# A change to a kernel

A Trainium2 kernel in Tile. Each change is traced through the code before it is run; then its result is given, and at the end why.

## The inputs

From the reference program:

~~~python
D_MODEL = 1024
BATCH = 1
SEQ = 1024
DEPTH = 2
MIX_WIDTH = D_MODEL
POOL_WIDTH = D_MODEL // 4
SG_WIDTH = D_MODEL // 4
SB_WIDTH = D_MODEL // 2
POOL_WINDOWS = (2, 4, 8, 16)
N_POOL_GROUPS = len(POOL_WINDOWS)
POOL_GW = POOL_WIDTH // N_POOL_GROUPS
CHUNK = 128
SG_HEADS = 4
SG_HD = SG_WIDTH // SG_HEADS
SB_HD = 64
SB_HEADS = SB_WIDTH // SB_HD
Q_BLOCK = 128
IN_COLS = POOL_WIDTH + 2 * SG_WIDTH + 3 * SB_WIDTH
D_FF = 4 * D_MODEL
EPS = 1e-6
kernel_name = "hybrid_pool_sgmlp_stickbreak_block"
_drawn_inputs = setup_inputs
def setup_inputs(seed: int = 0) -> dict:
    key = jax.random.key(seed)
    ks = jax.random.split(key, 16)
    f32 = jnp.float32
    nrm = lambda k, shape, s: jax.random.normal(k, shape, f32) * s
    return {
        "x": jax.random.normal(ks[0], (BATCH, SEQ, D_MODEL), f32),
        "norm1": 1.0 + nrm(ks[1], (DEPTH, D_MODEL), 0.02),
        "w_in": nrm(ks[2], (DEPTH, D_MODEL, IN_COLS), D_MODEL ** -0.5),
        "pool_w": nrm(ks[3], (DEPTH, N_POOL_GROUPS, POOL_GW, POOL_GW), POOL_GW ** -0.5),
        "pool_scale": 1.0 + nrm(ks[4], (DEPTH, POOL_WIDTH), 0.02),
        "sg_norm": 1.0 + nrm(ks[5], (DEPTH, SG_WIDTH), 0.02),
        "sg_w": nrm(ks[6], (DEPTH, SG_HEADS, CHUNK, CHUNK), 0.5 * CHUNK ** -0.5),
        "sg_b": 1.0 + nrm(ks[7], (DEPTH, SG_HEADS, CHUNK), 0.1),
        "w_out": nrm(ks[8], (DEPTH, MIX_WIDTH, D_MODEL), MIX_WIDTH ** -0.5),
        "norm2": 1.0 + nrm(ks[9], (DEPTH, D_MODEL), 0.02),
        "w_up": nrm(ks[10], (DEPTH, D_MODEL, D_FF), D_MODEL ** -0.5),
        "w_down": nrm(ks[11], (DEPTH, D_FF, D_MODEL), 0.5 * D_FF ** -0.5),
        "final_norm": 1.0 + nrm(ks[12], (D_MODEL,), 0.02),
    }
def setup_inputs(seed=0):
    import zlib
    import numpy as np
    out = dict(_drawn_inputs(seed))
    spreads = {}
    factors = {'norm1': 3.154, 'pool_scale': 6.15, 'sg_norm': 8.0, 'norm2': 4.087, 'final_norm': 2.892}
    for name, (base, spread) in spreads.items():
        noise = np.random.default_rng([zlib.crc32(name.encode()), seed]).standard_normal(out[name].shape)
        drawn = base * np.exp(spread * noise) if base else spread * noise
        out[name] = __import__('jax').numpy.asarray(drawn.astype(out[name].dtype))
    for name, factor in factors.items():
        out[name] = (out[name] * factor).astype(out[name].dtype)
    return out
~~~

## The kernel

This version passes the check below.

~~~python
from contextlib import ExitStack
import concourse.bass as bass
import concourse.tile as tile
from concourse import mybir
from concourse.masks import make_identity
F32 = mybir.dt.float32
F32R = mybir.dt.float32r
AF = mybir.ActivationFunctionType
ALU = mybir.AluOpType
PSUM = bass.MemoryType.PSUM
NOSYNC = mybir.DependencyClass.NoSync
P = 128
S = 1024
D = 1024
KT = D // P
CH = 512
NB = S // P
DEPTH = 2
NFT = 32
GRP = 4
NS = 4
NA = 8
NBIG = 4
BLK = (15, 11, 7, 3)
POOL_STEPS = 8
POOL_FROM = 22
PACED = 24
W_EARLY = 400
EVAC_EARLY = 400
TAIL = ((1, 0, 512), (0, 0, 256), (0, 256, 256))
OUT_POOL = (2, 5, 6)
EPS = 1e-6
WINDOWS = ((2, 4), (8, 16))
PADW = 16
GELU_A = 0.044715
GELU_B = 1.5957691216057308
ISQ = 0.125
C_N1 = 0
C_N2 = C_N1 + DEPTH * KT
C_NF = C_N2 + DEPTH * KT
C_PS = C_NF + KT
C_IC = C_PS + DEPTH * 2
C_END = C_IC + 2 * PADW
def trunk_kernel(tc, xT, w_in, w_out, w_up, w_down, pool_w, sgw, sgb, sgn, cst, outT):
    nc = tc.nc
    with ExitStack() as ctx:
        per = ctx.enter_context(tc.tile_pool(name="per", bufs=1))
        pps = ctx.enter_context(tc.tile_pool(name="pps", bufs=1, space=PSUM))
        ident = per.tile([P, P], F32, name="ident")
        make_identity(nc, ident)
        ones = per.tile([P, 2], F32, name="ones")
        nc.vector.memset(ones, 1.0)
        mhalf = per.tile([P, 4], F32, name="mhalf")
        nc.vector.memset(mhalf, -0.5)
        warm = per.tile([P, 2], F32, name="warm")
        nc.scalar.activation(warm, ones, AF.Sigmoid)
        cs = per.tile([P, C_END], F32, name="cs")
        nc.sync.dma_start(cs, cst)
        uid = [0]
        def nm(s):
            uid[0] += 1
            return f"{s}_{uid[0]}"
        def t512(tag, bufs, dt=F32, pool=None):
            return (pool or per).tile([P, CH], dt, tag=tag, name=nm(tag), bufs=bufs)
        def tmp():
            return t512("tmp", 4)
        def psj():
            return pps.tile([P, CH], F32, tag="pj", name=nm("pj"), bufs=2)
        misc = [None]
        def psm():
            return misc[0]()
        xh, xl, rbc, rst = {}, {}, {}, {}
        acc = {}
        def early(n):
            return tc.high_priority(offset=n)
        def split(hi, lo, src):
            nc.scalar.copy(hi, src)
            nc.vector.tensor_sub(lo, src, hi.bitcast(F32))
        def put_x(k, c, src, gain):
            g = cs[:, gain + k : gain + k + 1]
            h = t512("xh", 16, F32R)
            nc.scalar.activation(h, src, AF.Copy, scale=g)
            lo = t512("xl", 16, F32R)
            nc.vector.scalar_tensor_tensor(
                out=lo, in0=src, scalar=g, in1=h.bitcast(F32), op0=ALU.mult, op1=ALU.subtract
            )
            xh[k, c], xl[k, c] = h, lo
        def add_sq(k, c, src, two=None):
            if k == 0:
                acc[c] = []
            new = len(acc[c]) <= int(two is not None)
            if new:
                acc[c].append(t512("th", 2, F32, two) if acc[c] else t512("rbc", 3))
            a = acc[c][k % len(acc[c])]
            sq = a if new else tmp()
            if two is None or k % 2:
                nc.scalar.activation(sq, src, AF.Square)
            else:
                nc.gpsimd.tensor_mul(sq, src, src)
            if not new:
                (nc.vector if two is not None and k % 2 else nc.gpsimd).tensor_add(a, a, sq)
        def rms_col(c):
            rst[c] = inv_rms([[a[:, b * P : (b + 1) * P] for a in acc[c]] for b in range(4)])
        def inv_rms(blocks):
            ps = psm()
            n = len(blocks)
            for b, parts in enumerate(blocks):
                for i, a in enumerate(parts):
                    nc.tensor.matmul(ps[:, 2 * b : 2 * b + 2], a, ones, start=i == 0, stop=i == len(parts) - 1)
            r = per.tile([P, 4], F32, tag="rst", name=nm("rst"), bufs=4)
            nc.vector.tensor_scalar(
                out=r[:, 0:n], in0=ps[:, 0 : 2 * n].rearrange("p (b two) -> p b two", two=2)[:, :, 0],
                scalar1=1.0 / D, scalar2=EPS, op0=ALU.mult, op1=ALU.add,
            )
            nc.gpsimd.tensor_tensor(out=r[:, 0:n], in0=r[:, 0:n], in1=mhalf[:, 0:n], op=ALU.pow)
            return r
        def rms_row(c):
            rbc[c] = bcast(rst[c], 4)
        def bcast(r, n):
            pb = psm()
            for b in range(n):
                nc.tensor.matmul(pb[:, b * P : (b + 1) * P], r[:, b : b + 1].broadcast_to([P, P]), ident, start=True, stop=True)
            bc = t512("rbc", 3)
            nc.scalar.copy(bc[:, 0 : n * P], pb[:, 0 : n * P])
            return bc
        def rms(*cs_):
            for c in cs_:
                rms_col(c)
            for c in cs_:
                rms_row(c)
        def load_w(src, pool=None, tag="w", bufs=2):
            raw = per.tile([P, D], F32, tag="raw", name=nm("raw"), bufs=2)
            pool = pool or per
            h = pool.tile([P, D], F32R, tag=tag + "h", name=nm(tag + "h"), bufs=bufs)
            lo = pool.tile([P, D], F32R, tag=tag + "l", name=nm(tag + "l"), bufs=bufs)
            nc.sync.dma_start(raw, src)
            with early(W_EARLY):
                split(h, lo, raw)
            return h, lo
        pace = []
        def mm3(ps, wx, first, last):
            n = len(wx)
            for i, ((ah, al), (bh, bl)) in enumerate(wx):
                mm = nc.tensor.matmul(ps, ah, bh, start=first and i == 0, stop=False)
                if pace and first and i == 0:
                    tc.add_manual_dep(
                        mm.ins, pace.pop(), mybir.DependencyInfo(NOSYNC, mybir.DependencyReason.DATA), reason="pace"
                    )
                nc.tensor.matmul(ps, ah, bl, start=False, stop=False)
                nc.tensor.matmul(ps, al, bh, start=False, stop=last and i == n - 1)
        def proj(w, c, bank=None):
            ps = (bank or psj)()
            mm3(
                ps,
                [((w[0][:, k * P : (k + 1) * P], w[1][:, k * P : (k + 1) * P]), (xh[k, c], xl[k, c])) for k in range(KT)],
                True, True,
            )
            return ps
        def proj_tok(w2, c, o, out):
            for k in range(KT):
                xs_ = tuple(t[k, c][:, o * P : (o + 1) * P] for t in (xh, xl))
                ws_ = tuple(t[:, (k % 4) * 256 : (k % 4 + 1) * 256] for t in w2[k // 4])
                mm3(out, [(xs_, ws_)], k == 0, k == KT - 1)
        def tok_steps(w2, start, evac):
            bank = []
            def step(c, o):
                if o == 0:
                    start(c)
                if o % 2 == 0:
                    bank.append(psj())
                out = bank[-1][:, (o % 2) * 256 : (o % 2) * 256 + 256]
                proj_tok(w2, c, o, out)
                with early(EVAC_EARLY):
                    evac(c, o, out)
                if (c, o) == (0, 3):
                    prefetch()
            return [lambda c=c, o=o: step(c, o) for c in (1, 0) for o in range(4)]
        xd = ctx.enter_context(tc.tile_pool(name="xd", bufs=1, space=bass.MemoryType.DRAM))
        xres = {}
        for k in range(KT):
            for c in (1, 0):
                xres[0, k, c] = xT[k * P : (k + 1) * P, c * CH : (c + 1) * CH]
                xres[1, k, c] = xd.tile([P, CH], F32, tag=f"xd{k}{c}", name=f"xd_{k}_{c}")
        order = []
        for l in range(DEPTH):
            order += [w_in[l, i] for i in (4, 0, 12, 13, 5, 1, 6, 2, 14, 15, 7, 3, 8, 9, 16, 17, 10, 11)]
            order += [w_out[l, i] for i in (4, 5, 6, 7, 0, 1, 2, 3)]
            order += [w_up[l, i] for i in range(NFT)]
        ready = []
        def prefetch():
            if order:
                ready.append(load_w(order.pop(0)))
        def next_w(ahead=True):
            if not ready:
                prefetch()
            w = ready.pop(0)
            if ahead:
                prefetch()
            return w
        def next_two():
            return [next_w(False), next_w(False)]
        for l in range(DEPTH):
            yp = tc.tile_pool(name=f"yp{l}", bufs=1, side="right", reuse_waits="tile")
            yp_ = yp.__enter__()
            yatt, pa, xg, xu = {}, [], {}, {}
            arp = tc.tile_pool(name=f"ar{l}", bufs=1, side="right", reuse_waits="tile")
            ar = arp.__enter__()
            with (
                tc.tile_pool(name=f"at{l}", bufs=1, reuse_waits="tile") as at,
                tc.tile_pool(name=f"ap{l}", bufs=1, space=PSUM, reuse_waits="tile") as ap,
            ):
                misc[0] = lambda: ap.tile([P, CH], F32, tag="t", name=nm("t"), bufs=2)
                v2, kx, qh, ql = {}, {}, {}, {}
                HI = (slice(0, 64), slice(64, 128))
                LO = (slice(64, 128), slice(0, 64))
                def v_steps(hf):
                    w2 = []
                    def start(c):
                        if not w2:
                            w2.extend(next_two())
                        for pr in (2 * hf, 2 * hf + 1):
                            v2[pr, c] = (at if pr == 3 else ar).tile(
                                [P, 4, 2, P], F32R, tag=("v0", "v1", "v0", "v3")[pr], name=nm("v"), bufs=2
                            )
                    def evac(c, o, ps):
                        for i in range(2):
                            t = v2[2 * hf + i, c]
                            p3 = ps[:, i * P : (i + 1) * P].rearrange("p (h d) -> p h d", h=2)
                            sc = rst[c][:, o : o + 1]
                            nc.scalar.activation(t[:, o, :, 0:64], p3, AF.Copy, scale=sc)
                            nc.vector.scalar_tensor_tensor(
                                out=t[:, o, :, 64:128], in0=p3, scalar=sc,
                                in1=t[:, o, :, 0:64].bitcast(F32), op0=ALU.mult, op1=ALU.subtract,
                            )
                    return tok_steps(w2, start, evac)
                def k_evac(pr, c, ps):
                    t = tmp()
                    nc.vector.tensor_mul(t, ps, rbc[c])
                    for h in range(2):
                        kt = t512(f"kx{pr % 2}", 4, F32R, at if pr % 2 else ar)
                        nc.scalar.copy(kt[HI[h]], t[HI[h]])
                        nc.vector.tensor_sub(kt[LO[h]], t[HI[h]], kt[HI[h]].bitcast(F32))
                        kx[pr, h, c] = kt
                def q_evac(pr, c, ps):
                    t = tmp()
                    nc.vector.tensor_mul(t, ps, rbc[c])
                    qlo = t512("ql", 2, F32R, at)
                    for h in range(2):
                        qt = t512("qh", 4, F32R, at)
                        nc.scalar.copy(qt[HI[h]], t[HI[h]])
                        nc.gpsimd.tensor_scalar(
                            out=qt[LO[h]], in0=t[HI[h]], scalar1=1.0, scalar2=0.0, op0=ALU.mult, op1=ALU.add
                        )
                        nc.vector.tensor_sub(qlo[HI[h]], t[HI[h]], qt[HI[h]].bitcast(F32))
                        qh[pr, h, c] = qt
                    ql[pr, c] = qlo
                def qk_steps(pr):
                    w = []
                    def step(c, evac, new):
                        if new:
                            w.append(next_w())
                        ps = proj(w[-1], c)
                        with early(EVAC_EARLY):
                            evac(pr, c, ps)
                    return [
                        lambda c=c, evac=evac: step(c, evac, c == 1) for evac in (k_evac, q_evac) for c in (1, 0)
                    ]
                def sticks(pr, h, i):
                    c, o = divmod(i, 4)
                    qs = slice(o * P, (o + 1) * P)
                    prev, res = None, {}
                    for kc in ((0, 1) if c == 0 else (1,)):
                        lo = o * P if kc == c else 0
                        w = CH - lo
                        z = ap.tile([P, CH], F32, tag="z", name=nm("z"), bufs=3)
                        kt = kx[pr, h, kc]
                        nc.tensor.matmul(z[:, 0:w], qh[pr, h, c][:, qs], kt[:, lo:CH], start=True, stop=False)
                        mm = nc.tensor.matmul(z[:, 0:w], ql[pr, c][HI[h], qs], kt[HI[h], lo:CH], start=False, stop=True)
                        last_qk[0] = mm.ins.name
                        s = t512("s", NS, F32, at)
                        a = t512("a", NA, F32, at)
                        nc.scalar.activation(s[:, lo:CH], z[:, 0:w], AF.Sigmoid, scale=-ISQ)
                        nc.scalar.activation(a[:, lo:CH], z[:, 0:w], AF.Sigmoid, scale=ISQ)
                        if prev is None:
                            for t, fill in ((s, 1.0), (a, 0.0)):
                                nc.gpsimd.affine_select(
                                    out=t[:, lo : lo + P], in_=t[:, lo : lo + P], pattern=[[1, P]],
                                    compare_op=ALU.is_gt, fill=fill, base=0, channel_multiplier=-1,
                                )
                        else:
                            nc.gpsimd.tensor_mul(a[:, 0:1], a[:, 0:1], prev[:, CH - 1 : CH])
                        sl = s[:, lo:CH]
                        nc.vector.tensor_tensor_scan(
                            sl, sl, sl, 1.0 if prev is None else prev[:, CH - 1 : CH], ALU.mult, ALU.bypass
                        )
                        nc.gpsimd.tensor_mul(a[:, lo + 1 : CH], a[:, lo + 1 : CH], s[:, lo : CH - 1])
                        prev = s
                        res[kc] = a
                    return res
                def attend(pr, c, j, h, aw):
                    po = ap.tile([P, CH], F32, tag="av", name=nm("av"), bufs=1)
                    kbs = [2 * j + 1, 2 * j] + list(range(2 * j + 2, NB))
                    for u in range(0, len(kbs), 2):
                        pt = ap.tile([P, CH], F32, tag="t", name=nm("t"), bufs=2)
                        wd, spans = 0, []
                        for kb in kbs[u : u + 2]:
                            b0 = wd
                            for qq in range(2):
                                if kb < 2 * j + qq:
                                    continue
                                kc, ko = divmod(kb, 4)
                                nc.tensor.transpose(pt[:, wd : wd + P], aw[qq][kc][:, ko * P : (ko + 1) * P], ident)
                                wd += P
                            spans.append((kb, b0, wd))
                        th = t512("th", 2, F32R, at)
                        nc.scalar.copy(th[:, 0:wd], pt[:, 0:wd])
                        tl = t512("tl", 2, F32R, at)
                        nc.vector.tensor_sub(tl[:, 0:wd], pt[:, 0:wd], th[:, 0:wd].bitcast(F32))
                        for kb, b0, b1 in spans:
                            vv = v2[pr, kb // 4][:, kb % 4, h, :]
                            out = po[:, 0 : b1 - b0]
                            nc.tensor.matmul(out, vv, th[:, b0:b1], start=kb == kbs[0], stop=False)
                            nc.tensor.matmul(out, vv, tl[:, b0:b1], start=False, stop=kb == kbs[-1])
                    if (pr, c) not in yatt:
                        yatt[pr, c] = t512("y", 8, F32, yp_)
                    ysl = slice((j % 2) * 256, (j % 2) * 256 + 256)
                    yt = at.tile([P, 256], F32, tag="yt", name=nm("yt"), bufs=2)
                    nc.scalar.copy(yt[HI[h]], po[LO[h], 0:256])
                    nc.vector.tensor_add(yatt[pr, c][HI[h], ysl], po[HI[h], 0:256], yt[HI[h]])
                last_qk = [None]
                xs = {}
                def load_x(c, ks):
                    for k in ks:
                        xs[k, c] = t512(*(("a", NA) if len(xs) % 12 < 8 else ("s", NS)), F32, at)
                        nc.sync.dma_start(xs[k, c], xres[0, k, c])
                def use_x(c):
                    for k in range(KT):
                        put_x(k, c, xs[k, c], C_N1)
                    for k in range(KT):
                        add_sq(k, c, xs[k, c], at)
                if l == 0:
                    load_x(1, range(1))
                    prefetch()
                    load_x(1, range(1, 4))
                    prefetch()
                    load_x(1, range(4, 8))
                    use_x(1)
                    load_x(0, range(8))
                wkq = next_two()
                pkq = [ap.tile([P, CH], F32, tag="z", name=nm("z"), bufs=3) for _ in range(2)]
                for k in range(KT):
                    for w, ps in zip(wkq, pkq):
                        mm3(ps, [(tuple(t[:, k * P : (k + 1) * P] for t in w), (xh[k, 1], xl[k, 1]))], k == 0, k == KT - 1)
                if l == 0:
                    rms(1)
                    use_x(0)
                    rms(0)
                else:
                    rms(1, 0)
                k_evac(0, 1, pkq[0])
                q_evac(0, 1, pkq[1])
                units = [(pr, c, j, h) for pr in range(4) for c, j in ((1, 3), (1, 2), (0, 1), (0, 0)) for h in range(2)]
                fill = {}
                def spread(steps, lo, hi):
                    cost = [BLK[units[n][2]] for n in range(lo, hi)]
                    done, tot = 0, 0
                    for n in range(lo, hi):
                        tot += cost[n - lo]
                        upto = -(-len(steps) * tot // sum(cost))
                        fill.setdefault(n, []).extend(steps[done:upto])
                        done = upto
                vs = v_steps(0)
                def p0_step(i):
                    ps = proj(wkq[i], 0)
                    with early(EVAC_EARLY):
                        (k_evac, q_evac)[i](0, 0, ps)
                    prefetch()
                p0 = [lambda: p0_step(0), lambda: p0_step(1)]
                def pool_steps():
                    w = []
                    def step(i, c):
                        if c == 1:
                            w.append(next_w())
                            pa.append(ar.tile([P, S], F32, tag="v1", name=nm("pa"), bufs=2))
                        ps = proj(w[-1], c)
                        with early(EVAC_EARLY):
                            nc.vector.tensor_mul(pa[i][:, c * CH : (c + 1) * CH], ps, rbc[c])
                    return [lambda i=i, c=c: step(i, c) for i in range(2) for c in (1, 0)]
                def gate_v_steps():
                    w2 = []
                    def start(c):
                        if not w2:
                            w2.extend(next_two())
                        for hf in range(2):
                            xg[c, hf] = t512("kx0", 4, F32, ar)
                    def evac(c, o, ps):
                        nc.scalar.activation(
                            xg[c, o // 2][:, (o % 2) * 256 : (o % 2) * 256 + 256], ps, AF.Copy,
                            scale=rst[c][:, o : o + 1],
                        )
                    return tok_steps(w2, start, evac)
                def gate_u_steps():
                    w, t = [], []
                    def step(pr, c):
                        if c == 1:
                            w.append(next_w())
                            t.append(ar.tile([P, S], F32, tag="v0", name=nm("xu"), bufs=2))
                        xu[pr, c] = t[pr][:, c * CH : (c + 1) * CH]
                        ps = proj(w[-1], c)
                        with early(EVAC_EARLY):
                            nc.vector.tensor_mul(xu[pr, c], ps, rbc[c])
                    return [lambda pr=pr, c=c: step(pr, c) for pr in range(2) for c in (1, 0)]
                fill[0] = p0 + vs[0:4]
                fill[2] = vs[4:6]
                fill[3] = vs[6:8]
                spread(qk_steps(1), 4, 8)
                spread(qk_steps(2), 8, 16)
                vs = v_steps(1)
                fill[15] += vs[0:2]
                fill[16] = vs[2:4]
                spread(vs[4:8], 17, 20)
                spread(qk_steps(3), 19, 24)
                rest = pool_steps() + gate_v_steps() + gate_u_steps()
                spread(rest[0:POOL_STEPS], POOL_FROM, 32)
                pend = None
                for n, (pr, c, j, h) in enumerate(units):
                    aw = [sticks(pr, h, 2 * j + e) for e in range(2)]
                    if pend is not None:
                        attend(*pend)
                    for f in fill.get(n, ()):
                        if n >= PACED:
                            pace[:] = [last_qk[0]]
                        f()
                        pace.clear()
                    pend = (pr, c, j, h, aw)
                attend(*pend)
                for f in rest[POOL_STEPS:]:
                    f()
            pop = tc.tile_pool(name=f"po{l}", bufs=1, space=PSUM, reuse_waits="tile")
            pop_ = pop.__enter__()
            def pso():
                return pop_.tile([P, CH], F32, tag="po", name=nm("po"), bufs=4)
            def psg():
                return pop_.tile([P, CH], F32, tag="pg", name=nm("pg"), bufs=2)
            misc[0] = psg
            yq = tc.tile_pool(name=f"yq{l}", bufs=1, side="right", reuse_waits="tile")
            yq_ = yq.__enter__()
            yh, yl = {}, {}
            def split_y(half):
                for k in range(4):
                    for c in (1, 0):
                        if half == 1:
                            src = yatt[k, c]
                        elif k < 2:
                            src = pa[k][:, c * CH : (c + 1) * CH]
                        else:
                            src = xu[k - 2, c]
                        h, lo = t512("yh", 8, F32R, yq_), t512("yl", 8, F32R, yq_)
                        split(h, lo, src)
                        yh[4 * half + k, c], yl[4 * half + k, c] = h, lo
            def out_proj(half, evac):
                for mp in range(4):
                    w = next_w()
                    for me in range(2):
                        m = 2 * mp + me
                        for c in (1, 0):
                            ps = pso()
                            mm3(
                                ps,
                                [
                                    (
                                        tuple(t[:, (me * 4 + k) * P : (me * 4 + k + 1) * P] for t in w),
                                        (yh[4 * half + k, c], yl[4 * half + k, c]),
                                    )
                                    for k in range(4)
                                ],
                                True, True,
                            )
                            evac(m, c, ps)
            x1 = {}
            def first(m, c, ps):
                xr = tmp()
                nc.sync.dma_start(xr, xres[l, m, c])
                x1[m, c] = t512("xh", 16)
                nc.vector.tensor_add(x1[m, c], ps, xr)
            with tc.tile_pool(name=f"mx{l}", bufs=1, reuse_waits="tile") as mx:
                def big(dt=F32):
                    return mx.tile([P, S], dt, tag="big", name=nm("big"), bufs=NBIG)
                pw = tmp()[:, 0:256].rearrange("p (i d) -> p i d", i=2)
                nc.gpsimd.memset(pw, 0.0)
                for g in range(4):
                    r = slice((g % 2) * 64, (g % 2) * 64 + 64)
                    nc.sync.dma_start(pw[r, g // 2, r], pool_w[l, g])
                pwh = mx.tile([P, 2, P], F32R, name="pwh")
                nc.scalar.copy(pwh, pw)
                pwl = mx.tile([P, 2, P], F32R, name="pwl")
                nc.vector.tensor_sub(pwl, pw, pwh.bitcast(F32))
                for i in range(2):
                    a = pa[i]
                    cur, wdw = a, 1
                    sums = {}
                    while wdw < WINDOWS[i][1]:
                        rows = slice(64, 128) if 2 * wdw == WINDOWS[i][1] else slice(0, 128)
                        nx = big()
                        ln = S - wdw
                        nc.gpsimd.tensor_add(nx[rows, 0:ln], cur[rows, 0:ln], cur[rows, wdw:S])
                        nc.vector.tensor_copy(nx[rows, ln:S], cur[rows, ln:S])
                        cur = nx
                        wdw *= 2
                        sums[wdw] = cur
                    E0 = S - PADW
                    for e in range(2):
                        rows = slice(64 * e, 64 * e + 64)
                        win = WINDOWS[i][e]
                        sm = sums[win]
                        ic = cs[rows, C_IC + i * PADW : C_IC + (i + 1) * PADW]
                        nc.vector.tensor_mul(sm[rows, E0:S], sm[rows, E0:S], ic)
                        nc.vector.tensor_sub(a[rows, E0:S], sm[rows, E0:S], a[rows, E0:S])
                        nc.vector.scalar_tensor_tensor(
                            out=a[rows, 0:E0], in0=sm[rows, 0:E0], scalar=1.0 / win, in1=a[rows, 0:E0],
                            op0=ALU.mult, op1=ALU.subtract,
                        )
                    dh = big(F32R)
                    nc.scalar.copy(dh, a)
                    dl = big(F32R)
                    nc.vector.tensor_sub(dl, a, dh.bitcast(F32))
                    psc = cs[:, C_PS + 2 * l + i : C_PS + 2 * l + i + 1]
                    for c in (1, 0):
                        csl = slice(c * CH, (c + 1) * CH)
                        ps = psg()
                        mm3(ps, [((pwh[:, i, :], pwl[:, i, :]), (dh[:, csl], dl[:, csl]))], True, True)
                        nc.scalar.activation(a[:, csl], ps, AF.Copy, scale=psc)
                sw = tmp().rearrange("p (h t) -> p h t", h=4)
                nc.sync.dma_start(sw, sgw[l])
                nc.gpsimd.affine_select(
                    out=sw, in_=sw, pattern=[[0, 4], [-1, P]], compare_op=ALU.is_ge, fill=0.0,
                    base=0, channel_multiplier=1,
                )
                swh = mx.tile([P, 4, P], F32R, name="swh")
                nc.scalar.copy(swh, sw)
                swl = mx.tile([P, 4, P], F32R, name="swl")
                nc.vector.tensor_sub(swl, sw, swh.bitcast(F32))
                sb = mx.tile([P, 2, P], F32, name="sb")
                nc.sync.dma_start(sb, sgb[l])
                gn = mx.tile([P, 256], F32, name="gn")
                nc.sync.dma_start(gn, sgn[l].partition_broadcast(P))
                def gelu(dst, src, t):
                    nc.gpsimd.tensor_mul(t, src, src)
                    nc.gpsimd.tensor_scalar(out=t, in0=t, scalar1=GELU_A, scalar2=1.0, op0=ALU.mult, op1=ALU.add)
                    nc.gpsimd.tensor_mul(t, t, src)
                    nc.scalar.activation(t, t, AF.Sigmoid, scale=GELU_B)
                    nc.vector.tensor_mul(dst, src, t)
                for c in (1, 0):
                    t = big()
                    ss = mx.tile([P, 4], F32, tag="ss", name=nm("ss"), bufs=2)
                    for hf in range(2):
                        x = xg[c, hf]
                        th = t[:, hf * CH : (hf + 1) * CH]
                        gelu(x, x, th)
                        for o in range(2):
                            sl = slice(o * 256, (o + 1) * 256)
                            nc.scalar.activation(
                                th[:, sl], x[:, sl], AF.Square, accum_out=ss[:, 2 * hf + o : 2 * hf + o + 1]
                            )
                    nc.vector.tensor_scalar(out=ss, in0=ss, scalar1=1.0 / 256, scalar2=EPS, op0=ALU.mult, op1=ALU.add)
                    nc.gpsimd.tensor_tensor(out=ss, in0=ss, in1=mhalf, op=ALU.pow)
                    vh, vl = big(F32R), big(F32R)
                    for hf in range(2):
                        x = xg[c, hf]
                        for o in range(2):
                            sl = slice(o * 256, (o + 1) * 256)
                            nc.vector.scalar_tensor_tensor(
                                out=x[:, sl], in0=x[:, sl], scalar=ss[:, 2 * hf + o : 2 * hf + o + 1], in1=gn,
                                op0=ALU.mult, op1=ALU.mult,
                            )
                        split(vh[:, hf * CH : (hf + 1) * CH], vl[:, hf * CH : (hf + 1) * CH], x)
                    for pr in range(2):
                        u = xu[pr, c]
                        gelu(u, u, t512("gt", 3, F32, mx))
                        g = t512("gt", 3, F32, mx)
                        for b2 in range(2):
                            ps = psg()
                            for e in range(2):
                                o = 2 * b2 + e
                                vs = slice(o * 256 + pr * P, o * 256 + pr * P + P)
                                rhs = tuple(
                                    w_[:, 2 * pr : 2 * pr + 2, :].rearrange("p h t -> p (h t)") for w_ in (swh, swl)
                                )
                                mm3(ps[:, 256 * e : 256 * e + 256], [((vh[:, vs], vl[:, vs]), rhs)], True, True)
                            p4 = ps.rearrange("p (b h t) -> p b h t", b=2, h=2)
                            for h in range(2):
                                rows = slice(64 * h, 64 * h + 64)
                                nc.vector.tensor_add(
                                    g[rows, 256 * b2 : 256 * b2 + 256].rearrange("p (b t) -> p b t", b=2),
                                    p4[rows, :, h, :],
                                    sb[rows, pr, :].unsqueeze(1).broadcast_to([64, 2, P]),
                                )
                        nc.gpsimd.tensor_mul(u, u, g)
                split_y(1)
                out_proj(1, first)
            xap = tc.tile_pool(name=f"xa{l}", bufs=1, reuse_waits="tile")
            xap_ = xap.__enter__()
            xa = {}
            def second(m, c, ps):
                xa[m, c] = t512("xa", 16, F32, xap_)
                nc.vector.tensor_add(xa[m, c], ps, x1[m, c])
                put_x(m, c, xa[m, c], C_N2 + l * KT)
                add_sq(m, c, xa[m, c])
            split_y(0)
            out_proj(0, second)
            yq.__exit__(None, None, None)
            arp.__exit__(None, None, None)
            yp.__exit__(None, None, None)
            misc[0] = psg
            def finish(c, t, n, parts):
                nb = n // P
                bc = bcast(inv_rms([[a[:, b * P : (b + 1) * P] for a in parts] for b in range(nb)]), nb)[:, 0:n]
                per_dma = CH // n
                for k0 in range(0, KT, per_dma):
                    o = t512("xh", 16)
                    for e in range(per_dma):
                        k = k0 + e
                        x = xa[k, c][:, t : t + n]
                        oe = o[:, e * n : (e + 1) * n]
                        g = cs[:, C_NF + k : C_NF + k + 1]
                        if k % 8 in OUT_POOL:
                            nc.gpsimd.tensor_scalar(out=oe, in0=x, scalar1=g, scalar2=0.0, op0=ALU.mult, op1=ALU.add)
                            nc.gpsimd.tensor_mul(oe, oe, bc)
                        else:
                            nc.vector.scalar_tensor_tensor(out=oe, in0=x, scalar=g, in1=bc, op0=ALU.mult, op1=ALU.mult)
                    dst = outT[k0 * P : (k0 + per_dma) * P, c * CH + t : c * CH + t + n]
                    (nc.sync, nc.scalar)[k0 // per_dma % 2].dma_start(
                        dst.rearrange("(k p) t -> p k t", p=P), o.rearrange("p (k t) -> p k t", k=per_dma)
                    )
            with tc.tile_pool(name=f"ml{l}", bufs=1, reuse_waits="tile") as ml:
                rms(1, 0)
                for g in range(NFT // GRP):
                    last = g == NFT // GRP - 1
                    ah, al = {}, {}
                    for f in range(GRP):
                        w = next_w()
                        for c in (1, 0):
                            ps = proj(w, c, pso if (g, f) == (0, 1) else None)
                            r = tmp()
                            nc.vector.scalar_tensor_tensor(
                                out=r, in0=ps, scalar=0.0, in1=rbc[c], op0=ALU.max, op1=ALU.mult
                            )
                            h = t512("ah", 8, F32R, ml)
                            nc.scalar.activation(h, r, AF.Square)
                            nc.gpsimd.tensor_mul(r, r, r)
                            lo = t512("al", 8, F32R, ml)
                            nc.vector.tensor_sub(lo, r, h.bitcast(F32))
                            ah[f, c], al[f, c] = h, lo
                    wd = [load_w(w_down[l, g * GRP + f], ml, "d", 4) for f in range(GRP)]
                    if last and l == DEPTH - 1:
                        mcs = [(m, c, t, n) for c, t, n in TAIL for m in range(KT)]
                    else:
                        mcs = [(m, c, 0, CH) for m in range(KT) for c in (1, 0)]
                    for m, c, t, n in mcs:
                        ps = pso()[:, 0:n]
                        msl = slice(m * P, (m + 1) * P)
                        ts = slice(t, t + n)
                        mm3(
                            ps,
                            [((wd[f][0][:, msl], wd[f][1][:, msl]), (ah[f, c][:, ts], al[f, c][:, ts])) for f in range(GRP)],
                            True, True,
                        )
                        x = xa[m, c][:, ts]
                        nc.vector.tensor_add(x, ps, x)
                        if last and l < DEPTH - 1:
                            put_x(m, c, x, C_N1 + (l + 1) * KT)
                            nc.sync.dma_start(xres[l + 1, m, c], x)
                            add_sq(m, c, x)
                        elif last:
                            sq = t512("xl", 16, F32)[:, 0:n]
                            nc.scalar.activation(sq, x, AF.Square)
                            if m == 0:
                                sums = sq
                            elif m < KT - 1:
                                nc.gpsimd.tensor_add(sums, sums, sq)
                            else:
                                finish(c, t, n, (sums, sq))
            xap.__exit__(None, None, None)
            pop.__exit__(None, None, None)
def _layout(i):
    import numpy as np
    f = lambda a: np.ascontiguousarray(a)
    x = i["x"]
    w_in = i["w_in"]
    L = w_in.shape[0]
    def mtiles(w):
        r, c = w.shape[1:]
        return w.reshape(L, r // P, P, c // P, P).transpose(0, 3, 2, 1, 4).reshape(L, c // P, P, r)
    def vtiles(w):
        c = w.shape[2]
        return w.reshape(L, 2, 4, P, c // 256, 256).transpose(0, 4, 1, 3, 2, 5).reshape(L, c // 128, P, 1024)
    out = {}
    out["xT"] = f(x[0, ::-1].T)
    out["w_in"] = f(np.concatenate([
        mtiles(w_in[:, :, 768:1280]),
        mtiles(w_in[:, :, 1280:1792]),
        mtiles(w_in[:, :, 0:256]),
        mtiles(w_in[:, :, 256:512]),
        vtiles(w_in[:, :, 1792:2304]),
        vtiles(w_in[:, :, 512:768]),
    ], axis=1))
    wo = i["w_out"].reshape(L, 2, 4, P, 4, 2, P)
    out["w_out"] = f(wo.transpose(0, 1, 4, 3, 5, 2, 6).reshape(L, 8, P, 1024))
    out["w_up"] = f(mtiles(i["w_up"]))
    out["w_down"] = f(i["w_down"].reshape(L, NFT, P, D))
    out["pool_w"] = f(i["pool_w"])
    out["sgw"] = f(i["sg_w"][:, :, ::-1, ::-1].transpose(0, 3, 1, 2))
    sgb = i["sg_b"][:, :, ::-1].reshape(L, 2, 2, 1, P)
    out["sgb"] = f(np.broadcast_to(sgb, (L, 2, 2, 64, P)).transpose(0, 2, 3, 1, 4).reshape(L, P, 2, P))
    out["sgn"] = f(i["sg_norm"])
    col = lambda a: a.reshape(-1, P).T
    ic = np.empty((P, 2, PADW), np.float32)
    t = np.arange(PADW)[::-1] + 1
    for a in range(2):
        for e in range(2):
            ic[64 * e : 64 * e + 64, a] = 1.0 / np.minimum(t, WINDOWS[a][e])
    out["cst"] = f(np.concatenate([
        col(i["norm1"]), col(i["norm2"]), col(i["final_norm"]), col(i["pool_scale"]), ic.reshape(P, -1),
    ], axis=1))
    return out
def kernel(**inputs):
    import numpy as np
    import concourse.bacc as bacc
    from concourse.bass_utils import run_bass_kernel_spmd
    arrs = _layout({k: np.asarray(v) for k, v in inputs.items()})
    nc = bacc.Bacc("TRN2", target_bir_lowering=False, num_devices=1)
    arrays, args = {}, []
    for name, a in arrs.items():
        arrays[f"in_{name}"] = a
        args.append(nc.dram_tensor(f"in_{name}", a.shape, mybir.dt.from_np(a.dtype), kind="ExternalInput").ap())
    args.append(nc.dram_tensor("out_T", (D, S), F32, kind="ExternalOutput").ap())
    with tile.TileContext(nc, schedule_with_timeline_sim=True) as tc:
        trunk_kernel(tc, *args)
    r = run_bass_kernel_spmd(nc, [arrays], core_ids=[0])
    return r.results[0]["out_T"].T[::-1][None].copy()
~~~

## The check

Each version is built for the chip and then run in the instruction-level simulator with its race detector on. The run must end, and the outputs must be finite and agree with the reference within bounds. A version can fail by a data race, a semaphore race, a deadlock, NaN or inf, wrong values, a read of memory that it has not written, or a refusal by the build. The simulator fills memory that was never written with NaN and refuses most reads of bytes that still belong to an earlier tile. Tile gives a tile its slot at its first write; tiles of one tag take their slots in the order in which the code first writes them, while other ready work may be reordered; a deadlock over slots is found when the kernel is built. The race detector takes semaphore waits and drains, with what follows from them, as order. Queue order serves between TensorE's matmuls and transposes, except in the row-tile case below; on another engine it does not order a compute instruction's write after an earlier compute instruction's read, whatever the distance. It also counts as data races, when nothing orders them, two engines on one PSUM bank and 32-partition quadrant, reads included; two matmuls from different row tiles of one tiling mode into one bank and quadrant; and two Pool instructions in which different Q7 cores both read or both write the same 16 partitions, the cores being counted from each operand's start partition. A wait on an engine's compute instruction covers its earlier compute instructions. Most reads of SBUF or PSUM bytes last written under another tensor's name are refused, padding included.

## Change 1, to the kernel above

~~~diff
--- before.py
+++ after.py
@@ -90,7 +90,7 @@
                 acc[c] = []
             new = len(acc[c]) <= int(two is not None)
             if new:
-                acc[c].append(t512("th", 2, F32, two) if acc[c] else t512("rbc", 3))
+                acc[c].append(t512("rbc", 2) if two is None else t512("th" if acc[c] else "tl", 2, F32, two))
             a = acc[c][k % len(acc[c])]
             sq = a if new else tmp()
             if two is None or k % 2:
@@ -120,7 +120,7 @@
             pb = psm()
             for b in range(n):
                 nc.tensor.matmul(pb[:, b * P : (b + 1) * P], r[:, b : b + 1].broadcast_to([P, P]), ident, start=True, stop=True)
-            bc = t512("rbc", 3)
+            bc = t512("rbc", 2)
             nc.scalar.copy(bc[:, 0 : n * P], pb[:, 0 : n * P])
             return bc
         def rms(*cs_):
@@ -213,6 +213,10 @@
                 v2, kx, qh, ql = {}, {}, {}, {}
                 HI = (slice(0, 64), slice(64, 128))
                 LO = (slice(64, 128), slice(0, 64))
+                for h in range(2):
+                    for c in (1, 0):
+                        ql[h, c] = at.tile([P, CH], F32R, name=nm("ql"))
+                        nc.gpsimd.memset(ql[h, c][LO[h]].bitcast(F32), 0.0)
                 def v_steps(hf):
                     w2 = []
                     def start(c):
@@ -244,16 +248,14 @@
                 def q_evac(pr, c, ps):
                     t = tmp()
                     nc.vector.tensor_mul(t, ps, rbc[c])
-                    qlo = t512("ql", 2, F32R, at)
                     for h in range(2):
                         qt = t512("qh", 4, F32R, at)
                         nc.scalar.copy(qt[HI[h]], t[HI[h]])
                         nc.gpsimd.tensor_scalar(
                             out=qt[LO[h]], in0=t[HI[h]], scalar1=1.0, scalar2=0.0, op0=ALU.mult, op1=ALU.add
                         )
-                        nc.vector.tensor_sub(qlo[HI[h]], t[HI[h]], qt[HI[h]].bitcast(F32))
+                        nc.vector.tensor_sub(ql[h, c][HI[h]], t[HI[h]], qt[HI[h]].bitcast(F32))
                         qh[pr, h, c] = qt
-                    ql[pr, c] = qlo
                 def qk_steps(pr):
                     w = []
                     def step(c, evac, new):
@@ -275,7 +277,7 @@
                         z = ap.tile([P, CH], F32, tag="z", name=nm("z"), bufs=3)
                         kt = kx[pr, h, kc]
                         nc.tensor.matmul(z[:, 0:w], qh[pr, h, c][:, qs], kt[:, lo:CH], start=True, stop=False)
-                        mm = nc.tensor.matmul(z[:, 0:w], ql[pr, c][HI[h], qs], kt[HI[h], lo:CH], start=False, stop=True)
+                        mm = nc.tensor.matmul(z[:, 0:w], ql[h, c][:, qs], kt[:, lo:CH], start=False, stop=True)
                         last_qk[0] = mm.ins.name
                         s = t512("s", NS, F32, at)
                         a = t512("a", NA, F32, at)
~~~

### Trace

1. The hunks.
- H1, `add_sq`: with `two` given, the first accumulator moves from "rbc" in `per` to "tl" (2 bufs, pool `at`). With `two is None` it stays "rbc", now 2 bufs.
- H2, `bcast`: "rbc" goes from 3 to 2 bufs.
- H3: four persistent `ql[h, c]` tiles, [128, 512] F32R in `at`. A GpSimd memset zeroes the `LO[h]` half through `.bitcast(F32)`.
- H4, `q_evac`: `tensor_sub` writes `ql[h, c][HI[h]]`; tag "ql" is gone.
- H5, `sticks`: the second matmul contracts over 128 partitions, `ql[h, c][:, qs]` against `kt[:, lo:CH]`, same PSUM tag "z".

2. "tl" in layer 0. Can the accumulators starve?
- `use_x(1)`: k=0 takes "tl" slot A, k=1 takes "th" slot A.
- `rms(1)` reads both in the `inv_rms` matmuls, which frees them.
- `use_x(0)` takes slot B of each and `rms(0)` reads them.
- `attend` asks for "tl" later. The shape is [128, 512] at 4 bytes either way, so slot size is unchanged. Two tiles on two slots need no wait.

3. "rbc" with 2 slots, layer 0 attention. `rms_row(1)` takes slot 0 and `rms_row(0)` slot 1. Nothing else takes the tag until `second`. The last readers are the `tensor_mul(xu[pr, c], ps, rbc[c])` lines in `gate_u_steps`.

4. "rbc" at `second`. At m=0, `acc[1]` and `acc[0]` each need a slot held by an attention `rbc`. Those readers are all traced earlier and depend on nothing in `second`, so the slots free.
- `rms(1, 0)` runs `rms_col(1)` and `rms_col(0)` before either `rms_row`. Each `acc[c]` is released after its four `inv_rms` matmuls.
- `rms_row(1)`: the ScalarE copy into `bc` waits for a slot. The matmuls that release the accumulators need PSUM "pg" (2 bufs). Order of "pg" tiles: ps(1), ps(0), pb(1), pb(0). ps(1) is freed by `tensor_scalar(out=r...)`, which needs only an "rst" slot (4 bufs). pb(1) follows, and `bc` finds `acc[1]` released. The chain runs forward only.

5. "rbc" at the end of the layer 0 MLP, g=7. `add_sq(0, 1, x)` and `add_sq(0, 0, x)` need both slots, held by the MLP's `rbc[1]` and `rbc[0]`. Their last readers are `scalar_tensor_tensor(out=r, in0=ps, ..., in1=rbc[c])` for f=0..3 of g=7. The x that `add_sq` squares comes from `mm3` over `ah[f, c]`, which itself depends on those reads for its c. For c=1 the slot needed may be freed by its own chain, and for c=0 likewise. No cycle forms. Layer 1's `rms(1, 0)` repeats step 4 with PSUM tag "t" (2 bufs).

6. "rbc" in `finish`, layer 1. Three `bcast` calls for TAIL (1,0,512), (0,0,256), (0,256,256). The first two take the slots of the MLP `rbc`, whose readers precede. The third waits for the first `bc`, read by eight output multiplies into "xh" tiles. Those do not depend on the third piece. It closes as a plain wait.

7. Values of H5. `kt` holds k_hi on `HI[h]` and k_lo on `LO[h]`, both written in `k_evac`. `ql[h, c]` holds q_lo on `HI[h]` and 0 on `LO[h]`. The product is q_lo·k_hi + 0·k_lo, equal to the old term, with k_lo finite. Both halves of `ql` are written under its own name before the first `sticks`: the memset at the top, then `q_evac(0, 1, ...)` before unit 0 and `p0_step(1)` in `fill[0]` before unit 4. The memsets run once per layer, inside the `with`. Both matmuls into `z` now span all 128 rows, so no row-tile pair remains.

8. Does `ql[h, c]` get overwritten before its readers are traced? The old `ql[pr, c]` was a fresh tile per pair; the new one is overwritten in program order. Units: n = 8·pr + 0..3 use c=1, 8·pr + 4..7 use c=0. Fill n runs after `sticks` of unit n. Steps are [k1, k0, q1, q0]. `BLK[j]`: j=3 gives 3, j=2 gives 7, j=1 gives 11, j=0 gives 15.
- `spread(qk_steps(1), 4, 8)`: costs 11, 11, 15, 15, sum 52. upto = ceil(44/52)=1, ceil(88/52)=2, ceil(148/52)=3, 4. So q1 lands at n=6 and q0 at n=7. Pair 0's last c=1 read is unit 3 and last c=0 read is unit 7, traced before fill 7. First reads by pair 1 are units 8 and 12. Safe.
- `spread(qk_steps(2), 8, 16)`: costs 3, 3, 7, 7, 11, 11, 15, 15; running 3, 6, 13, 20, 31, 42, 57, 72. upto = 1, 1, 1, 2, 2, 3, 4, 4. So k1 at n=8, k0 at n=11, q1 at n=13, q0 at n=14.

9. Following n=14. q1 at n=13 is safe, since pair 1's c=1 reads end at unit 11. q0 at n=14 runs `q_evac(2, 0, ps)`, whose loop `for h in range(2)` writes both `ql[0, 0]` and `ql[1, 0]` with pair 2's q_lo. Unit 15 is (pr=1, c=0, j=0, h=1). Its `sticks(1, 1, 0)` and `sticks(1, 1, 1)` read `ql[1, 0][:, qs]` after that write. `qh[1, 1, 0]` is still pair 1's tile, keyed by pr. Tile orders the read after the write, so this is no race: unit 15 multiplies pair 2's q_lo with pair 1's k_hi. In the old code `ql[2, 0]` waited for the slot of `ql[1, 0]` and unit 15 read the correct tile.

10. Pair 3: `spread(qk_steps(3), 19, 24)`, costs 7, 11, 11, 15, 15; running 7, 18, 29, 44, 59. upto = 1, 2, 2, 3, 4. q1 at n=22, q0 at n=23, after unit 23's `sticks`. Safe. The stale read is confined to one head, query blocks 0 and 1, in both layers.

11. How large is the error? q_lo = t − round_F32R(t). The Trainium skill does not say how many mantissa bits a float32r write keeps. With gain 3.154, q and k have standard deviation near 3.15. If q_lo is about 2^-12 of q, the wrong term is roughly sqrt(2·64)·3.15²·2^-13·0.125, near 2e-3 in the logit, on 256 tokens of one head of eight. With coarser rounding it grows in proportion; with no rounding in the simulator q_lo is zero and the fault vanishes. The kernel's three-matmul scheme points to bounds tight enough to notice the low terms. The bounds themselves are not printed.

12. Is there a new cycle from the write at n=14? The VectorE write waits on earlier matmul reads of `ql[·, 0]` (units 12 to 14). Unit 15 now waits for that write, and the `tensor_sub` reads `qt`, a "qh" tile (4 bufs). Allocation order: (0,c1)×2, (0,c0)×2, (1,c1)×2, (1,c0)×2, (2,c1)×2, (2,c0)×2. At n=14, `qh[2,0,0]` takes the slot of `qh[1,0,0]`, last read by unit 14. `qh[2,1,0]` needs a slot while live tiles are `qh[1,1,0]`, `qh[2,0,1]`, `qh[2,1,1]`, `qh[2,0,0]`: all four slots.

13. Following that wait. `qh[1,1,0]` is released only after unit 15's first matmuls, four of them: (i=0, kc=0), (0,1), (1,0), (1,1), each into its own "z" tile, 3 bufs. Each `z` is released after its sigmoids, which follow the second matmul, which reads `ql[1, 0]`, which waits on `tensor_sub`, which waits on `qh[2,1,0]`'s slot. The fourth first matmul needs a fourth `z` slot and never gets one. The other three "qh" tiles are read by units 16 onward, whose `z` tiles come later in tag order. So no "qh" slot frees. This corrects step 9: the stale read is never reached, because the slots form a cycle.

14. Build legality. `ql` grows from 4 KiB to 8 KiB per partition and "rbc" shrinks by 2 KiB, net +2 KiB; the total cannot be formed reliably. The memsets start at partitions 64 or 0 on distinct tiles. An F32-typed write into a tile consumed as F32R is new; the Trainium skill does not say whether it is refused.

15. Weighing. The cycle "qh" slot → `tensor_sub` into `ql[1, 0]` → unit 15's second matmul → "z" release → fourth first matmul → `qh[1,1,0]` release holds on every schedule and should be found at build. A refusal over space or the F32 memset is possible and could come earlier. Wrong values rank last, hidden behind the cycle. The forecast is a deadlock.

Verdict before the run: it deadlocks (chance of passing: 4 in 100).

### Result

The version deadlocked.

~~~text
DeadlockException: Deadlock detected!
Tile z_429_2012 (needed by I-2013, InstMatmult from kernel.py::279) is waiting for a slot of tag 'z' of pool 'ap0' (bufs=3); all of that tag's slots are held by z_420_1976, z_423_1989, z_426_1999.
Tile qh_419_1972 (needed by I-1973, InstTensorCopy from kernel.py::253) is waiting for a slot of tag 'qh' of pool 'at0' (bufs=4); all of that tag's slots are held by qh_273_1351, qh_391_1845, qh_392_1849, qh_418_1968.
Tile kx1_546_2683 (needed by I-2684, InstTensorCopy from kernel.py::245) is waiting for a slot of tag 'kx1' of pool 'at0' (bufs=4); all of that tag's slots are held by kx1_185_965, kx1_213_1087, kx1_522_2575, kx1_523_2578.
Tile pa_605_2913 (needed by I-2939, InstTensorTensor from kernel.py::389) is waiting for a slot of tag 'v1' of pool 'ar0' (bufs=2); all of that tag's slots are held by v_112_477, v_139_678.
Tile pj_634_3067 (needed by I-3068, InstMatmult from kernel.py::144) is waiting for a slot of tag 'pj' of pool 'pps' (bufs=2); all of that tag's slots are held by pj_606_2914, pj_607_2940.
Tile wh_639_3103 (needed by I-3106, InstTensorCopy from kernel.py::77) is waiting for a slot of tag 'wh' of pool 'per' (bufs=2); all of that tag's slots are held by wh_518_2543, wh_603_2908.
Tile raw_819_4004 (needed by I-4007, InstDMACopy from kernel.py::136) is waiting for a slot of tag 'raw' of pool 'per' (bufs=2); all of that tag's slots are held by raw_638_3102, raw_721_3457.
If the tiles on a line above must be live at the same time, raise bufs= for their tag or give some of them another tag.
  line 739, in kernel: with tile.TileContext(nc, schedule_with_timeline_sim=True) as tc:
~~~

## Trying a fix

Steps 12 and 13 found this cycle. `z_429` is unit 15's fourth `z`, behind `z_420`, `z_423` and `z_426`; `qh_419` is `qh[2,1,0]`, waiting for `qh_273`, which is `qh[1,1,0]`. The q0 step of pair 2 must follow unit 15's `sticks`.

~~~diff
--- before.py
+++ after.py
@@ -417,5 +417,7 @@
                 fill[3] = vs[6:8]
                 spread(qk_steps(1), 4, 8)
-                spread(qk_steps(2), 8, 16)
+                qk2 = qk_steps(2)
+                spread(qk2[0:3], 8, 15)
+                fill[15] = qk2[3:4]
                 vs = v_steps(1)
                 fill[15] += vs[0:2]
~~~

Three steps over costs 3, 3, 7, 7, 11, 11, 15 (sum 57) still land at n=8, 11 and 13. q0 now runs in `fill[15]`, before `vs[0:2]`, so unit 15 reads pair 1's `ql[1, 0]` and frees its `qh` without waiting. Pairs 1 and 3 already write after their last readers. Weight order is unchanged. The main risk is a later refusal of the F32 memset into a tile that F32R matmuls read; space is a smaller one. Chance of passing: 66 in 100.

The patched version passed the check.

The run confirms that with `fill[15] = qk2[3:4]` the slots no longer form a cycle, and that the F32 memset is accepted; the patched version was not run on a chip. It cures the fault. It gives up q0's place in unit 14's fill, so that projection is traced behind unit 15's `sticks`. The change's other hunks stay, but no run tested one alone.

## Why change 1 failed

A slot frees only after all of its tile's readers have run; the rule comes from the code and the message. An overwrite traced before a reader makes that reader wait, so the overwrite must not itself need a slot whose release waits for that reader. Here `qh_273` frees only after unit 15's fourth first matmul, which needs one of the three "z" slots that are held until unit 15's reads of `ql[1, 0]` have run. In the passing kernel the same "qh" wait stands, but unit 15 read its own `ql`, keyed by pair, so the wait ended.

On a chip. The build stops while the instructions are being ordered, so no program exists and nothing reaches a chip.

The trace in hindsight. Step 13 decided it, on the slot count of step 12. Step 9 is false as written where it has unit 15 multiply pair 2's q_lo with pair 1's k_hi, since that matmul is never scheduled; step 13 withdraws it. The stale read in the last sentence of step 10 falls with it. In the patched version that read is gone too, because q0 is traced after unit 15's `sticks`; its size in step 11 rested on a guessed rounding and was not run. The patched version keeps "rbc" at 2 bufs and the "tl" accumulator, which agrees with steps 2 to 6. It also keeps the memset through `.bitcast(F32)` into an F32R tile and the four persistent `ql` tiles, so the check accepts the write and the space that step 14 doubted.

To carry over. When a tile allocated per loop pass becomes one persistent tile overwritten in place, place each early overwrite against the last traced reader of the old value. A reader of the old value that is traced after the overwrite gets the new value, even where no slot is short. Where the overwrite also needs a slot whose release waits for that reader, directly or through other slots, the build deadlocks.
